# A change to a kernel

A Trainium2 kernel in raw Bass. Each change is traced through the code before it is run; then its result is given, and at the end why.

## The inputs

From the reference program:

~~~python
D_MODEL = 1024
BATCH = 1
SEQ = 512
DEPTH = 2
N_A_LAYERS = DEPTH // 2
N_B_LAYERS = DEPTH - N_A_LAYERS
HEAD_DIM = 64
RWKV_HEADS = D_MODEL // HEAD_DIM
D_DECAY_LORA = max(32, int(round(1.8 * D_MODEL ** 0.5 / 32)) * 32)
D_AAA_LORA = max(32, int(round(1.8 * D_MODEL ** 0.5 / 32)) * 32)
D_MV_LORA = max(32, int(round(1.3 * D_MODEL ** 0.5 / 32)) * 32)
D_GATE_LORA = max(32, int(round(0.6 * D_MODEL ** 0.8 / 32)) * 32)
GN_EPS = 64e-5
N_Q_HEADS = D_MODEL // HEAD_DIM
N_KV_HEADS = 2
GROUP = N_Q_HEADS // N_KV_HEADS
WINDOW = 128
BLOCK = WINDOW
FFN_DIM = 4 * D_MODEL
RMS_EPS = 1e-6
DEPTH_2 = 1
CTX_LEN = 256
GRID_W = 64
RET_W = D_MODEL // 2
RET_HEADS = 4
RET_HEAD_DIM = RET_W // RET_HEADS
FOURIER_W = D_MODEL - RET_W
FOURIER_GROUPS = 4
FOURIER_GROUP_DIM = FOURIER_W // FOURIER_GROUPS
MIX_W = RET_W + FOURIER_W
IN_W = 4 * RET_W + FOURIER_W
D_FF = ((8 * D_MODEL // 3 + 127) // 128) * 128
CONV_WIDTH = 3
CHUNK = 128
ROPE_BASE = 10000.0
NORM_EPS = 1e-6
def setup_inputs(seed=0):
    out = dict(first_inputs(seed))
    for name, value in second_inputs(seed + 1).items():
        if name != "x":
            out[name + "_2"] = value
    return out
def setup_inputs(seed=0):
    import zlib
    import numpy as np
    out = dict(_drawn_inputs(seed))
    spreads = {}
    factors = {'a_w1': 8.0,
     'a_w2': 8.0,
     'a_gn_g': 5.183,
     'a_gn_b': 4.317,
     'kv_norm': 8.0,
     'k_gain': 8.0,
     'b_q_gain': 8.0,
     'b_sinks': 96.64,
     'b_ada_2': 2.683,
     'g_mix_pre_2': 2.745,
     'g_mix_post_2': 17.422,
     'g_ffn_pre_2': 3.058,
     'g_ffn_post_2': 17.031,
     'conv_b_2': 25.625}
    for name, (base, spread) in spreads.items():
        noise = np.random.default_rng([zlib.crc32(name.encode()), seed]).standard_normal(out[name].shape)
        drawn = base * np.exp(spread * noise) if base else spread * noise
        out[name] = __import__('jax').numpy.asarray(drawn.astype(out[name].dtype))
    for name, factor in factors.items():
        out[name] = (out[name] * factor).astype(out[name].dtype)
    return out
~~~

## The kernel

This version passes the check below. Parts that the changes do not touch are left out, as marked.

~~~python
import math
from contextlib import ExitStack, contextmanager
import numpy as np
import concourse.bass as bass
from concourse import mybir
F32 = mybir.dt.float32
F32R = mybir.dt.float32r
ALU = mybir.AluOpType
ACT = mybir.ActivationFunctionType
AX = mybir.AxisListType
P = 128
C = 1024
CB = C // P
T = 512
# ... lines 15 to 44 left out
SQUARES = ["ident", "ones", "blk64", "rot", "gz", "gm", "lvl01", "lvl23", "lvl4id"]
SQ_AT = {n: i for i, n in enumerate(SQUARES)}
N_SQ = len(SQUARES)
# ... lines 48 to 53 left out
def constants():
    i = np.arange(P)
    t, s = i[:, None], i[None, :]
    sq = {
        "ident": t == s, "ones": np.ones((P, P)),
# ... lines 59 to 64 left out
    sq["gz"] = np.concatenate([upper_in, (tt // 2 == ss // 2) & upper], 1)
    sq["gm"] = np.concatenate([upper_in, upper], 1)
    sq["lvl01"], sq["lvl23"] = np.concatenate(level[0:2], 1), np.concatenate(level[2:4], 1)
    sq["lvl4id"] = np.concatenate([level[4], tt == ss], 1)
    squares = np.concatenate([np.asarray(sq[n], np.float32) for n in SQUARES], 1)
# ... lines 70 to 73 left out
    heads = np.concatenate([sel.reshape(P, 64), spread(np.ones((CB, P), np.float32)), centre], 1)
# ... lines 75 to 81 left out
    after = np.maximum(e, 0).astype(np.float32)
    before = np.maximum(-e, 0).astype(np.float32)
# ... lines 84 to 105 left out
        self.sem, self.name, self.book, self.n = sem, name, book, 0
# ... lines 107 to 135 left out
def program(nc, t, out, book):
    ctx = ExitStack()
    with ctx:
# ... lines 139 to 144 left out
        sqs = at("sqs", 2, [N_SQ * P])
# ... lines 146 to 157 left out
        def sq(name):
            return sqs[:, SQ_AT[name] * P:(SQ_AT[name] + 1) * P]
        def col(name, j=0):
            return vec[:, COLS[name] + j:COLS[name] + j + 1]
        PB = [ctx.enter_context(nc.psum_tensor(f"bank{i}", [P, 512], F32)) for i in range(8)]
        def sem(name):
            return ctx.enter_context(nc.semaphore(name))
# ... lines 165 to 178 left out
            for s in mine:
                s.begin()
            with eng.Fori(0, n) as i:
                yield Loop(name, i, units)
            for s in mine:
                s.end(name, n, units)
        w_raw = [sem(f"w_raw{s}") for s in range(SLOTS)]
        w_hi, w_lo = sem("w_hi"), sem("w_lo")
        phase = sem("phase")
        in_c, in_k, in_v, in_tri = sem("in_c"), sem("in_k"), sem("in_v"), sem("in_tri")
        in_ctx, rc_out, rc_in = sem("in_ctx"), sem("rc_out"), sem("rc_in")
        in_x = [sem(f"in_x{q}") for q in range(4)]
        spill, fill, in_g = sem("spill"), sem("fill"), sem("in_g")
        stored = sem("stored")
        phases = {"pe": 0, "act": 0, "dve": 0, "pool": 0, "sp": 0}
        def phase_done(who):
            phases[who] += 1
            return 4 * phases[who]
        def turn(v, loop):
            return v if loop is None else loop.i * loop.units + v
        lin, x_sum = STEP["pe_lin"], STEP["dve_mlp"]
        def used(u, loop):
            if loop is not None and u < loop.first:
                return lin.at(("used", u + loop.units), loop, ago=1)
            return lin.at(("used", u), loop)
        def turn_before(steps, key, tag, loop):
            if tag == "b":
                return steps.at(key("b"), loop, ago=1)
            last = ("last", key("b"))
            return steps.at(last if (steps.name, last) in book else key("b"))
# ... lines 209 to 215 stand in the diff
        UKV = UM0 + 64
        UQ = UKV + 4
        UBO = UQ + 8
        UM1 = UBO + 8
        UCTX = UM1 + 64
        UIN = UCTX + 8
        UOUT = UIN + 20
        UF = UOUT + 8
        UEND = UF + 66
        lambda8 = lambda n, kb, dt=F32: at(n, kb, [CB, T], dt)
        XT, SIGT = lambda8("XT", 64), at("SIGT", 64, [TB, C])
        H = at("H", 80, [CB, T + 1])
        now, shifted = (lambda kb: H[:, kb, 1:T + 1]), (lambda kb: H[:, kb, 0:T])
        V, KM = lambda8("V", 112), lambda8("KM", 128)
        G = lambda8("G", 144)
        RA = at("RA", 144, [2, CB, T])
        R, K_ = RA[:, 0], RA[:, 1]
        AA = lambda8("AA", 176)
        OMU = at("OMU", 9.5, [48])
        TRI = at("TRI", 6.75, [2 * (HC + 1)])
        NR = 3
        xmh = [at(f"xmh{i}", 192 + 2 * i, [T], F32R) for i in range(NR)]
        xml = [at(f"xml{i}", 192 + 6 + 2 * i, [T], F32R) for i in range(NR)]
        RS = at("RS", 204, [T])
        XM = [at(f"XM{i}", 96.25 + 2 * i, [T]) for i in range(NR)]
        lw1 = at("lw1", 112.25, [CB, LORA_W])
        la1 = at("la1", 114.25, [CB, LORA_A])
        lg1 = at("lg1", 116.25, [CB, LORA_G])
        lw2 = at("lw2", 121.25, [C])
        la2 = at("la2", 125.25, [C])
# ... lines 246 to 364 left out
        def four(name):
            return sq(name).unsqueeze(1).to_broadcast([P, 4, P])
        def half_of(name, n):
            return sq(name)[:, n * HC:(n + 1) * HC]
# ... lines 369 to 393 left out
            return m[rows_of(cb), cb // 4 * P:cb // 4 * P + P]
        def tok(j):
            return slice(j * HC, (j + 1) * HC)
        def head(h):
            return slice(HD * h, HD * h + HD)
        def quad(ap):
            return ap.rearrange("p (a b) -> p a b", a=4)
        def chunk(c):
            return slice(c * P, (c + 1) * P)
        rsp = nc.dram_tensor("rc_spill", (P, CTX), F32).ap()
        xsp = nc.dram_tensor("x_spill", (P, CB * T), F32).ap()
        gsp = nc.dram_tensor("g_spill", (P, CB * T), F32).ap()
        block = ctx.enter_context(nc.Block())
        w_rkv = t["a_w_rkv"]
        @block.sync
        def _(sp):
            def load(u, src, dst=None, loop=None):
                if u >= SLOTS:
                    sp.wait_ge(w_lo, turn(u - SLOTS + 1, loop))
                sp.dma_start(raw[u % SLOTS][:, :] if dst is None else dst(raw[u % SLOTS]), src).then_inc(w_raw[u % SLOTS], 16)
            def load_rkv(u):
                p, half, j = u // 8, u // 4 % 2, u % 4
                load(u, w_rkv[(1, 0, 2)[p], 2 * j * P:(2 * j + 2) * P, half * 512:half * 512 + 512].rearrange("(a p) n -> p a n", p=P),
                     dst=lambda r: r[:].rearrange("p (a n) -> p a n", a=2))
            for q in range(4):
                sp.dma_start(XT[:, 2 * q:2 * q + 2, :], t["x"][:, 2 * q:2 * q + 2, :]).then_inc(in_x[q], 16)
                if q == 0:
                    sp.dma_start(sqs[:, 0:2 * P], t["k_sq"][:, 0:2 * P]).then_inc(in_k, 16)
                if q == 1:
                    sp.dma_start(vec[:], t["vec"]).then_inc(in_v, 16)
            sp.dma_start(sqs[:, 2 * P:], t["k_sq"][:, 2 * P:]).then_inc(in_c, 16)
# ... lines 425 to 431 stand in the diff
            sp.dma_start(lg2b[:], t["a_g2"][P:2 * P, :]).then_inc(in_c, 16)
            sp.dma_start(lw2[:], t["a_w2"]).then_inc(in_c, 16)
            sp.dma_start(la2[:], t["a_a2"]).then_inc(in_c, 16)
            sp.dma_start(TRI[:], t["k_tri"]).then_inc(in_tri, 16)
            rows = lambda w, k, n0=0: w[k * P:(k + 1) * P, n0:n0 + 1024]
            for u in range(4):
                load_rkv(u)
            sp.wait_ge(STEP["act_lora"].sem, STEP["act_lora"].at(("out", CB - 1)))
            sp.dma_start(gsp.rearrange("p (a b) -> p a b", a=CB), G[:]).then_inc(spill, 16)
            sp.wait_ge(STEP["dve_prep"].sem, STEP["dve_prep"].at("rc"))
            sp.dma_start(rsp, RCF[:]).then_inc(rc_out, 16)
            for u in range(4, 24):
                load_rkv(u)
            sp.wait_ge(STEP["pe_rec"].sem, STEP["pe_rec"].at(("y", NCH // 2 - 2, 2 * CB - 1)))
            sp.dma_start(G2[:], gsp.rearrange("p (a b) -> p a b", a=CB)).then_inc(in_g, 16)
            for u in range(4):
                load(UWO + u, rows(t["a_wo"], u))
            sp.wait_ge(STEP["pe_rec"].sem, STEP["pe_rec"].at(("y", NCH // 2 - 1, 2 * CB - 1)))
            sp.dma_start(X[:], t["x"]).then_inc(fill, 16)
            for u in range(4, 8):
                load(UWO + u, rows(t["a_wo"], u))
            dmo = STEP["dve_mod"]
            def load_modulation(k, tag, n, lp):
                if k >= 4:
                    sp.wait_ge(dmo.sem, dmo.at(("sum", tag, k - 4), lp))
                elif tag == "a":
                    sp.wait_ge(dmo.sem, dmo.at("cpos"))
                else:
                    sp.wait_ge(dmo.sem, turn_before(dmo, lambda g: ("sum", g, k + 4), tag, lp))
                sp.dma_start(ADW[k % 4][:], t["w_ada_2"][k * P:(k + 1) * P, bass.ds(n * AC, AC)]).then_inc(in_mod[k % 4], 16)
            def load_turn(layer, u0, tag, n, lp):
# ... lines 463 to 481 left out
            sp.dma_start(CPOS[:], t["k_cpos"]).then_inc(in_a, 16)
            load_mlp(0, UM0, "mlp0")
            for j in range(4):
                load(UKV + j, t["w_kv"][2 * j * P:(2 * j + 2) * P, :].rearrange("(a p) n -> p a n", p=P),
                     dst=lambda r: r[:, 0:512].rearrange("p (a n) -> p a n", a=2))
            sp.dma_start(BAND[:], t["k_band"]).then_inc(in_c, 16)
            for u0, name in ((UQ, "b_wq"), (UBO, "b_wo")):
                for u in range(8):
                    half, j = u // 4, u % 4
                    load(u0 + u, t[name][2 * j * P:(2 * j + 2) * P, half * 512:half * 512 + 512].rearrange("(a p) n -> p a n", p=P),
                         dst=lambda r: r[:].rearrange("p (a n) -> p a n", a=2))
# ... lines 493 to 498 left out
            for dst, name in ((COS[:], "k_cos"), (SIN[:], "k_sin"), (RAMP[:], "k_ramp"), (AFT[:], "k_after"), (BEF[:], "k_before"),
                              (DFTC[:], "k_dftc"), (DFTL[:], "k_dftl")):
                sp.dma_start(dst, t[name]).then_inc(in_t, 16)
            for j in range(6, 16):
                load(UIN + j, rows(t["w_in_2"], j % 8, 1024 * (j // 8)))
            for j in range(4):
                load(UIN + 16 + j, t["w_in_2"][2 * j * P:(2 * j + 2) * P, 2048:2560].rearrange("(a p) n -> p a n", p=P),
                     dst=lambda r: r[:].rearrange("p (a n) -> p a n", a=2))
# ... lines 507 to 523 left out
        def _(act):
# ... lines 525 to 538 left out
            for kb in range(CB):
# ... lines 540 to 542 left out
                act.activation(SQ4[kb % 4][:], XT[:, kb, :], ACT.Square).then_inc(an.sem, an.step(("sq", "n0", kb)))
# ... lines 544 to 603 left out
                    act.wait_ge(lin.sem, lin.at(("bank", v // 8, m)))
# ... lines 605 to 642 left out
            def score_copies(j):
                for job, dst in ((2, LL[j % 4][:]), (5, VT[j % 4][:]), (6, KT[:, :, tok(j)]), (7, BT[:, :, tok(j)])):
                    act.wait_ge(STEP["pe_score"].sem, STEP["pe_score"].at((j, job)))
                    act.activation(dst, pairs(PB[job][:]), ACT.Copy).then_inc(at_.sem, at_.step((j, job)))
# ... lines 647 to 693 left out
            def gained_hi(name, dst, gain, kb):
                act.activation(dst[:, kb, :], X[:, kb, :], ACT.Copy, scale=1.0 if gain is None else col(gain, kb)).then_inc(an.sem, an.step(("hi", name, kb)))
            def square_of(name, kb, block_):
                if kb >= 4:
                    act.wait_ge(pn.sem, pn.at(("sum", name, kb - 4)))
                act.activation(SQ4[kb % 4][:], block_, ACT.Square).then_inc(an.sem, an.step(("sq", name, kb)))
# ... lines 700 to 704 left out
            def x_stats(name, prev, dst, gain, last_unit, order):
                for what, kb in order:
# ... lines 707 to 709 left out
                    else:
                        if kb == CB - 1:
                            act.wait_ge(lin.sem, used(last_unit, None))
                        gained_hi(name, dst, gain, kb)
# ... lines 714 to 768 left out
            act.dma_start(KD[0][HD:P, :], KD[0][0:HD, :]).then_inc(kdup, 16)
            act.dma_start(KD[1][0:HD, :], KD[1][HD:P, :]).then_inc(kdup, 16)
# ... lines 771 to 802 left out
                        act.wait_ge(da.sem, da.at(("to", p - 2)))
# ... lines 804 to 819 left out
            def modulated_hi(name, dst, tmp, shift, n=T, only=range(CB)):
                for kb in only:
                    act.wait_ge(dad.sem, dad.at(("t", name, kb)))
                    act.activation(dst[:, kb, :n], tmp[kb % 2][:, :n], ACT.Identity, bias=shift(kb)).then_inc(aad.sem, aad.step(("hi", name, kb)))
# ... lines 824 to 840 left out
                act.wait_ge(lin.sem, lin.at(("bank", "ctx", 2 * tb + 1)))
# ... lines 842 to 858 left out
                act.wait_ge(lin.sem, lin.at(("bank", "g", m)))
# ... lines 860 to 866 left out
            act.wait_ge(in_t, 112)
# ... lines 868 to 875 left out
                act.wait_ge(lin.sem, lin.at(("bank", "f", g)))
# ... lines 877 to 881 left out
            def ret_square(h):
                act.wait_ge(prt.sem, prt.at(("out", h)))
                act.activation(RSQ[:], PB[6][:], ACT.Square).then_inc(art.sem, art.step(("sq", h)))
# ... lines 885 to 911 left out
            def square_at(name, pos, block_):
# ... lines 913 to 915 left out
                act.activation(SQ4[pos % 4][:], block_, ACT.Square).then_inc(an.sem, an.step(("sq", name, kb)))
# ... lines 917 to 923 left out
                act.wait_ge(lin.sem, lin.at(("bank", "mx", m)))
# ... lines 925 to 943 left out
                        act.wait_ge(lin.sem, lin.at(("bank", name, q, 2 * j + hf), loop))
# ... lines 945 to 958 left out
                act.wait_ge(lin.sem, lin.at(("bank", "down", m)))
# ... lines 960 to 962 left out
        def _(dve):
# ... lines 964 to 1088 left out
            def score_masks(j):
                for job, dst, mask in ((0, GBZ[j % 4][:, 0:4, :], "gz"), (1, GBZ[j % 4][:, 4:8, :], "gz"),
                                       (3, GKM[j % 4][:, 0:4, :], "gm"), (4, GKM[j % 4][:, 4:8, :], "gm")):
                    dve.wait_ge(STEP["pe_score"].sem, STEP["pe_score"].at((j, job)))
                    dve.tensor_tensor(dst, quad(PB[job][:]), four(mask), ALU.mult).then_inc(ds.sem, ds.step((j, job)))
# ... lines 1094 to 1177 left out
                    dve.wait_ge(lin.sem, lin.at(("bank", stage, m), loop))
# ... lines 1179 to 1193 left out
            def decay_rates():
# ... lines 1195 to 1223 left out
                dve.wait_ge(in_a, 16)
# ... lines 1225 to 1257 left out
                        dve.wait_ge(lin.sem, lin.at(("bank", nm + "up", m), lp))
# ... lines 1259 to 1296 left out
            dve.wait_ge(dn.sem, k)
            dve.wait_ge(lin.sem, lin.at(("bank", "kv", 0)))
            dve.tensor_tensor(KF[:], PB[1][:], RS[:], ALU.mult).then_inc(dk.sem, dk.step("kf"))
            dve.wait_ge(lin.sem, lin.at(("bank", "kv", 1)))
            dve.tensor_tensor(VF[:], PB[2][:], RS[:], ALU.mult).then_inc(dk.sem, dk.step("vf"))
            split_lo(UQ + 3)
            dve.wait_ge(akv.sem, akv.at("kroot"))
            dve.reciprocal(RKN[:], RKN[:]).then_inc(dk.sem, dk.step("krs"))
            dve.wait_ge(dk.sem, dk.at("krs"))
            for j in range(2):
                dve.scalar_tensor_tensor(KD[j][head(j), :], KF[head(j), :], col("k_gain")[head(j), :], RKN[head(j), :], ALU.mult, ALU.mult).then_inc(dk.sem, dk.step("kn"))
            split_lo(UQ + 4)
            split_lo(UQ + 5)
            def queries(half):
                for cb in range(4 * half, 4 * half + 4):
                    dve.wait_ge(lin.sem, lin.at(("bank", "q", cb)))
                    dve.tensor_tensor(QF[:, cb, :], PB[(4, 0)[half] + cb % 4][:], RS[:], ALU.mult).then_inc(dk.sem, dk.step(("q", cb)))
            def query_scales(half):
                dve.wait_ge(akv.sem, akv.at(("qroot", half)))
                dve.reciprocal(QNI[:], QNI[:]).then_inc(dk.sem, dk.step(("qni", half)))
            def query_normed(cb):
                dve.wait_ge(pkv.sem, pkv.at(("qbc", cb // 4)))
                dve.wait_ge(akv.sem, akv.at(("qsq", cb)))
                dve.scalar_tensor_tensor(QF[:, cb, :], QF[:, cb, :], QG[:, cb:cb + 1], PB[(4, 0)[cb // 4] + cb % 4][:], ALU.mult, ALU.mult).then_inc(dk.sem, dk.step(("qn", cb)))
            queries(0)
            split_lo(UQ + 6)
            split_lo(UQ + 7)
            query_scales(0)
            split_lo(UBO)
            split_lo(UBO + 1)
            dve.wait_ge(dn.sem, dn.at("heads"))
# ... lines 1328 to 1334 stand in the diff
                if i < NT:
                    cb, n, p = i // 4, i % 4, i // 2
                    st = stats(p)
                    for par in range(2):
                        h, c = 2 * cb + par, 2 * (i % 2) + par
                        dve.wait_ge(pa.sem, pa.at(("s", i)))
                        if i >= 3:
                            dve.wait_ge(pa.sem, pa.at(("tr", i - 3)))
                        if p >= 4:
                            dve.wait_ge(pa.sem, pa.at(("bc", p - 4)))
                        dve.tensor_tensor_reduce(S1[i % 3][:, par * 256:(par + 1) * 256], PB[4 + par][:, 0:256], BAND[:, 1 if n else 0, :],
                                                 -(2.0 ** (-8.0 * (h + 1) / HEADS)), SINKM[:, h:h + 1], ALU.add, ALU.min, st[:, c:c + 1]).then_inc(
                            da.sem, da.step(("nm", i, par)))
                    if i % 2 == 1:
                        dve.wait_ge(da.sem, da.at(("nm", i, 1)))
                        both = vec[:, COLS["sinks"] + 2 * cb:COLS["sinks"] + 2 * cb + 2].unsqueeze(1).to_broadcast([P, 2, 2])
                        dve.tensor_tensor(st[:, 8:12].rearrange("p (a b) -> p a b", a=2), st[:, 0:4].rearrange("p (a b) -> p a b", a=2), both, ALU.add).then_inc(da.sem, da.step(("sink", p)))
                if i == 1:
                    query_scales(1)
                if 5 <= i <= 8:
                    query_normed(i - 1)
                if i % 2 == 0 and 2 <= i < NT + 2:
                    p = (i - 2) // 2
                    st = stats(p)
                    dve.wait_ge(aat.sem, aat.at(("exp", p)))
                    dve.tensor_tensor(st[:, 12:16], st[:, 4:8], st[:, 8:12], ALU.add).then_inc(da.sem, da.step(("den", p)))
                    dve.wait_ge(da.sem, da.at(("den", p)))
                    dve.reciprocal(st[:, 12:16], st[:, 12:16]).then_inc(da.sem, da.step(("rden", p)))
                if i % 2 == 1 and i >= 5:
                    p = (i - 5) // 2
                    dve.wait_ge(aat.sem, aat.at(("o", p)))
                    if p >= 2:
                        dve.wait_ge(da.sem, da.at(("ol", p - 2)))
                    dve.tensor_tensor(TO[p % 2][:], OR[p % 2][:], PB[7][:, 256:512], ALU.mult).then_inc(da.sem, da.step(("to", p)))
# ... lines 1369 to 1371 left out
                    dve.wait_ge(da.sem, da.at(("to", p)))
# ... lines 1373 to 1421 left out
            dve.wait_ge(in_t, 112)
# ... lines 1423 to 1440 left out
                dve.wait_ge(lin.sem, lin.at(("bank", "qk", m)))
# ... lines 1442 to 1447 left out
                dve.wait_ge(lin.sem, lin.at(("bank", "v", tb)))
# ... lines 1449 to 1469 left out
            def ret_gated(h):
                dve.wait_ge(art.sem, art.at(("sq", h)))
# ... lines 1472 to 1518 left out
            for m in range(CB):
                dve.wait_ge(an.sem, an.at(("sq", "mx", m)))
# ... lines 1521 to 1525 left out
            def add_normed(src, gain, bank, dst, blocks, steps, mark):
                for n, kb in enumerate(blocks):
                    dve.scalar_tensor_tensor(src[:, kb, :], src[:, kb, :], gain[:, kb:kb + 1], bank[:], ALU.mult, ALU.mult).then_inc(steps.sem, steps.step(("nx", mark, kb)))
                    if n >= BY_POOL:
                        dve.wait_ge(steps.sem, steps.at(("nx", mark, kb)))
                        dve.tensor_tensor(dst[:, kb, :], dst[:, kb, :], src[:, kb, :], ALU.add).then_inc(steps.sem, steps.step((mark, kb)))
# ... lines 1532 to 1565 left out
            split_run(UF + 44, NFB - 3)
            for m in DOWN:
                dve.wait_ge(an.sem, an.at(("sq", "fo", m)))
                dve.tensor_copy(FO[:, m, :], PB[m][:]).then_inc(dff.sem, dff.step(("fo", m)))
            token_rstd("fo")
            dve.wait_ge(fill, 32)
            add_normed(FO, GFP, PB[6], X2, DOWN, dff, "out")
        @block.tensor
        def _(pe):
            pn, pl = STEP["pe_norm"], STEP["pe_lora"]
            def sums4(name, bank, kbs):
                for kb in kbs:
                    g = kb % 4
                    pe.wait_ge(STEP["act_norm"].sem, STEP["act_norm"].at(("sq", name, kb)))
                    pe.matmul(bank[32 * g:32 * g + 32, :], sq("ones")[:, 0:32], SQ4[g][:], start=kb < 4, stop=kb >= 4).then_inc(pn.sem, pn.step(("sum", name, kb)))
            def total(name, bank):
                pe.wait_ge(STEP["act_norm"].sem, STEP["act_norm"].at(("part", name)))
                pe.matmul(bank[:], sq("ones"), PART[name][:], start=True, stop=True).then_inc(pn.sem, pn.step(("total", name)))
            def token_sum(name, columns, first, last, kb, buffer):
                if first:
                    pe.wait_ge(STEP["dve_norm"].sem, STEP["dve_norm"].at("zero"))
                    pe.matmul(columns[:, 0:TB], sq("ones"), ZERO.to_broadcast([P, TB]), start=True, stop=False)
                pe.wait_ge(STEP["act_norm"].sem, STEP["act_norm"].at(("sq", name, kb)))
                for tb in range(TB):
                    mm = pe.matmul(columns[:, tb:tb + 1], buffer[:, chunk(tb)], sq("ones")[:, 0:1], start=False, stop=last and tb == TB - 1)
                mm.then_inc(pn.sem, pn.step(("sum", name, kb)))
            def token_spread(name, bank):
                pe.wait_ge(STEP["dve_norm"].sem, STEP["dve_norm"].at(("rstd", name)))
                for tb in range(TB):
                    mm = pe.matmul(bank[:, chunk(tb)], RTOK[:, 1, tb:tb + 1].to_broadcast([P, P]), sq("ident"), start=True, stop=True)
                mm.then_inc(pn.sem, pn.step(("spread", name)))
            def idle_work(n, bank):
                for _ in range(n):
                    pe.matmul(bank[:], sq("ones"), sqs[:, 0:T], start=True, stop=True)
            def product(o, u, wc, xh, xl_, start, stop):
                w, r = whi[u % SLOTS], wlo[u % SLOTS]
                pe.matmul(o, w[:, wc], xh, start=start, stop=False)
                pe.matmul(o, w[:, wc], xl_, start=False, stop=False)
                return pe.matmul(o, r[:, wc], xh, start=False, stop=stop)
            def token_product(o, u, wc, xh, xl_, start, stop):
                w, r = whi[u % SLOTS], wlo[u % SLOTS]
                pe.matmul(o, xh, w[:, wc], start=start, stop=False)
                pe.matmul(o, xl_, w[:, wc], start=False, stop=False)
                return pe.matmul(o, xh, r[:, wc], start=False, stop=stop)
            pe.wait_ge(in_k, 16)
# ... lines 1611 to 1618 stand in the diff
                pe.matmul(PB[0][:], lg1[:, kb, 0:P], xl[kb][:], start=kb == 0, stop=kb == CB - 1)
                pe.matmul(PB[1][0:LORA_G - P, :], lg1[:, kb, P:LORA_G], xl[kb][:], start=kb == 0, stop=kb == CB - 1).then_inc(
                    pl.sem, pl.step(("used", kb), ("hid", "g")))
            for kb in range(CB):
# ... lines 1623 to 1628 stand in the diff
                pe.matmul(PB[2][0:LORA_W, :], lw1[:, kb, :], xl[n % CB][:], start=kb == 0, stop=kb == CB - 1)
                pe.matmul(PB[2][LORA_W:P, :], la1[:, kb, :], xl[(n + 1) % CB][:], start=kb == 0, stop=kb == CB - 1).then_inc(
                    pl.sem, pl.step(("used", n), ("used", n + 1), ("hid", "wa")))
            pe.wait_ge(STEP["dve_prep"].sem, STEP["dve_prep"].at("pad rows"))
            pe.wait_ge(al.sem, al.at("hidg"))
            for q in range(3 * CB):
                m, o = q % CB, PB[4 + q % 4][:]
                if q == CB + 4:
                    pe.wait_ge(al.sem, al.at("cpart"))
                    pe.matmul(PB[3][:, CTX:2 * CTX], sq("ones"), CPT[:], start=True, stop=True).then_inc(pl.sem, pl.step("ctotal"))
                if q == CB:
                    pe.wait_ge(al.sem, al.at("hidwa"))
                if q >= 4:
                    pe.wait_ge(al.sem, al.at(("out", q - 4)))
                if q < CB:
                    pe.matmul(o, lg2a[:, chunk(m)], hidg0[:], start=True, stop=False)
                    mm = pe.matmul(o, lg2b[:, chunk(m)], hidg1[:], start=False, stop=True)
                elif q < 2 * CB:
                    mm = pe.matmul(o, hidw[:, chunk(m // 2)], lw2[:, m % 2 * 512:m % 2 * 512 + 512], start=True, stop=True)
                else:
                    mm = pe.matmul(o, la2[:, chunk(m)], hida[:], start=True, stop=True)
                mm.then_inc(pl.sem, pl.step(("out", q)))
            pp, ps, pi, pt, pr, pg = (STEP["pe_" + n] for n in ("prep", "score", "inv", "tok", "rec", "gn"))
            aprep, dp = STEP["act_prep"], STEP["dve_prep"]
            def key_sum(i):
                if i == 0:
                    pe.wait_ge(al.sem, al.at(("out", 3 * CB - 1)))
                for q in range(4):
                    pe.wait_ge(aprep.sem, aprep.at(("ksq", 4 * i + q)))
                for q in range(4):
# ... lines 1659 to 1694 left out
                            lin.sem, lin.step(("bank", v // 8, m), ("turn", v), ("used", u)))
# ... lines 1696 to 1804 left out
                        n, cb = divmod(i - 2, CB)
                        j = 2 * g + n
                        pe.wait_ge(drc.sem, drc.at(("u", g, i - 2)))
                        if j < NCH - 1:
                            if i >= 4:
                                pe.wait_ge(drc.sem, drc.at(("s", 2 * g + (i - 4) // CB, (i - 4) % CB)))
                            for h in range(2):
                                pe.matmul(PB[4 + p][head(h), 0:HD], BT[head(h), cb, tok(j)], UB[p][head(h), :], start=True, stop=False)
                            for h in range(2):
                                mm = pe.matmul(PB[4 + p][head(h), 0:HD], KT[head(h), cb, tok(j)], VT[j % 4][head(h), cb, :], start=False, stop=True)
                            mm.then_inc(pr.sem, pr.step(("s", g, i - 2)))
                        if i >= 4:
                            pe.wait_ge(arc.sem, arc.at(("y", g, i - 4)))
                        for h in range(2):
                            pe.matmul(PB[6 + p][head(h), 0:HD], SM[j % 2][head(h), cb, :], RT[head(h), cb, tok(j)], start=True, stop=False)
                        for h in range(2):
                            pe.matmul(PB[6 + p][head(h), 0:HD], UB[p][head(h), :], GBZ[j % 4][head(h), cb, 0:HC], start=False, stop=False)
                        for h in range(2):
                            mm = pe.matmul(PB[6 + p][head(h), 0:HD], VT[j % 4][head(h), cb, :], GKM[j % 4][head(h), cb, 0:HC], start=False, stop=True)
                        mm.then_inc(pr.sem, pr.step(("y", g, i - 2)))
            for g in range(NCH // 2 + 1):
                for j in (2 * g, 2 * g + 1):
                    if j < NCH:
                        scores(j)
                if g > 0:
                    recurrence(g - 1)
                if g < NCH // 2:
                    inverse(g)
            pe.drain().then_inc(phase, 1)
            pe.wait_ge(phase, phase_done("pe"))
            for cb in range(CB):
                mm = pe.matmul(PB[7][rows_of(cb), :], sums_of(cb), KT[:, cb, :], start=cb < 4, stop=cb >= 4)
            mm.then_inc(pg.sem, pg.step("var"))
            dg = STEP["dve_gn"]
            idle_work(4, PB[0])
            pe.wait_ge(dg.sem, dg.at("gni"))
            for i in range(2):
                for q in range(4):
                    mm = pe.matmul(PB[4 * i + q][:], spread_of(selg, 4 * i + q), KNI[rows_of(q), :], start=True, stop=True)
                mm.then_inc(pg.sem, pg.step(("bc", i)))
            dmlp = STEP["dve_mlp"]
            def wide(u0, mh, ml, stage, loop=None, ready=None, free=None, zero=None, late=(), after=None, order=range(CB)):
                banks = [m for m in late if isinstance(m, int)]
                def block_(k, m):
                    if k == 0 and free is not None:
                        owner, value = (free[0], free[1](m)) if isinstance(free, tuple) else (free[m][0], free[m][0].at(free[m][1]))
                        pe.wait_ge(owner.sem, value)
                    if k == 0 and m == 0 and zero is not None:
                        pe.wait_ge(zero[0].sem, zero[0].at(zero[1], loop))
                    product(PB[m][:], u0 + k, chunk(m), mh[:, order[k], :], ml[:, order[k], :], k == 0, k == CB - 1).then_inc(
                        lin.sem, lin.step(("bank", stage, m), ("used", u0 + k)))
                for k in range(CB):
                    if ready is not None:
                        owner, what = ready if isinstance(ready, tuple) else ready[k]
                        pe.wait_ge(owner.sem, owner.at((*what, order[k] % 4 if isinstance(ready, list) else k), loop))
                    pe.wait_ge(w_lo, turn(u0 + k + 1, loop))
                    for m in (*range(1, CB), 0) if k == 0 and zero is not None else range(CB):
                        if not (k < 3 and m in banks):
                            block_(k, m)
                        if after is not None and (k, m) in after:
                            after[k, m]()
                    if k == 2:
                        for m in late:
                            if isinstance(m, int):
                                for k2 in range(3):
                                    block_(k2, m)
                            else:
                                m()
# ... lines 1873 to 1876 left out
            def mlp(layer, u0, name, prev):
                def rooted():
                    pe.wait_ge(STEP["act_norm"].sem, STEP["act_norm"].at(("root", name)))
                def work(tag, u, lp):
                    nm = name + tag
                    if tag == "a":
                        wide(u, inh, inl, nm + "up", lp, ready=(STEP["dve_norm"], ("lo", name)), free=(x_sum, lambda m: x_done(prev, m)),
                             late=(rooted, 0), after={(0, 7): lambda: sums4(name, PB[0], range(4)), (1, 7): lambda: sums4(name, PB[0], range(4, CB)),
                                                      (2, 4): lambda: total(name, PB[0])})
                    else:
                        wide(u, inh, inl, nm + "up", lp, free=(x_sum, lambda m: turn_before(x_sum, lambda g: ("x", name + g, m), tag, lp)))
                    evicted = (dmlp, lambda m: dmlp.at(("r", nm, m), lp))
                    if layer == 1:
                        pe.wait_ge(dmlp.sem, dmlp.at(("r", nm, 0), lp))
                        pe.wait_ge(dmo.sem, dmo.at(("sum", tag, CB - 1), lp))
                        for g in range(4):
                            part = ADS[0][:, g * T:g * T + T] if g < 3 else ADS[1][:]
                            mm = pe.matmul(PB[0][32 * g:32 * g + 32, :], sq("ones")[:, 0:32], part, start=True, stop=True)
                        mm.then_inc(pad.sem, pad.step(("rows", tag)))
                        def columns():
                            pe.wait_ge(aad.sem, aad.at(("rows", tag), lp))
                            for b in range(4):
                                mm = pe.matmul(PB[0][:, b:b + 13:4], ROWS[:, chunk(b)], sq("ident")[:, 0:P:32], start=True, stop=True)
                            mm.then_inc(pad.sem, pad.step(("columns", tag)))
                        wide(u + 8, hidh, hidl, nm, lp, ready=(dmlp, ("hl", nm)), free=evicted, zero=(dmo, ("columns", tag)), after={(0, 5): columns})
                    else:
                        wide(u + 8, hidh, hidl, nm, lp, ready=(dmlp, ("hl", nm)), free=evicted)
                work("a", u0, None)
                with turns(pe, "pe", name, 2, 16) as lp:
                    lp.first = u0 + 16
                    work("b", u0 + 16, lp)
                work("c", u0 + 48, None)
            pe.wait_ge(dg.sem, dg.at(("scaled", 0)))
            idle_work(3, PB[0])
            wide(UWO, inh, inl, "wo", ready=(dg, ("lo",)), free=(dg, lambda m: dg.at(("scaled", m))))
            mlp(0, UM0, "mlp0", "wo")
            pkv, dk = STEP["pe_kv"], STEP["dve_kv"]
            for j in range(4):
                pe.wait_ge(w_lo, UKV + j + 1)
                for a in range(2):
                    kb = 2 * j + a
                    pe.wait_ge(STEP["dve_norm"].sem, STEP["dve_norm"].at(("lo", "kv", kb)))
                    if kb == 7:
                        total("kv", PB[0])
                    for m in range(2):
                        product(PB[1 + m][:], UKV + j, slice(a * 256 + m * P, a * 256 + (m + 1) * P), inh[:, kb, :], inl[:, kb, :], kb == 0, kb == 7).then_inc(
                            lin.sem, lin.step(("bank", "kv", m), ("used", UKV + j)))
                if j in (1, 2):
                    sums4("kv", PB[0], range(4 * j - 4, 4 * j))
            pa, aat, da, akv = STEP["pe_att"], STEP["act_att"], STEP["dve_att"], STEP["act_kv"]
            def half_block(stage, u0, bank, m, kb, mh, ml):
                c, u = kb % 2 * 512 + m % 4 * P, u0 + kb // 2
                product(PB[bank][:], u, slice(c, c + P), mh[:, kb, :], ml[:, kb, :], kb == 0, kb == CB - 1).then_inc(
                    lin.sem, lin.step(("bank", stage, m), ("used", u)))
            def key_value():
                pe.wait_ge(akv.sem, akv.at("ksq"))
                pe.matmul(PB[3][:], sq("blk64"), KSQR[:], start=True, stop=True).then_inc(pkv.sem, pkv.step("kmean"))
                pe.wait_ge(dk.sem, dk.at("vf"))
                pe.wait_ge(STEP["act_norm"].sem, STEP["act_norm"].at(("root", "kv")))
                for n in range(TB):
                    mm = pe.transpose(PB[0][:, chunk(n)], VF[:, chunk(n)], sq("ident"))
                mm.then_inc(pkv.sem, pkv.step("vt"))
            def query_sums(half):
                for cb in range(4 * half, 4 * half + 4):
                    pe.wait_ge(akv.sem, akv.at(("qsq", cb)))
                for cb in range(4 * half, 4 * half + 4):
                    mm = pe.matmul(PB[0 if half else 4][rows_of(cb), :], sums_of(cb), SQ4[cb % 4][:], start=True, stop=True)
# ... lines 1944 to 1962 left out
            pe.wait_ge(kdup, 32)
            pe.wait_ge(dk.sem, dk.at("kn"))
            NT = 32
            for i in range(NT + 4):
# ... lines 1967 to 1987 left out
                if 2 <= i < NT + 2:
# ... lines 1989 to 1994 left out
                    for j in range(4):
                        mm = pe.transpose(PB[6][:, chunk(j)], S1[k % 3][:, chunk(j)], sq("ident"))
# ... lines 1997 to 2005 left out
                if i >= 4 and i % 2 == 0:
# ... lines 2007 to 2009 left out
                    pe.wait_ge(*((da.sem, da.at(("to", p - 1))) if p else (dk.sem, dk.at(("qn", 3)))))
# ... lines 2011 to 2019 left out
                    for half in range(2):
                        for par in range(2):
                            c = 12 + 2 * half + par
                            mm = pe.matmul(PB[7][head(par), 256 + half * P:256 + half * P + P], st[:, c:c + 1].to_broadcast([P, HD]), sq("ident"), start=True, stop=True)
# ... lines 2024 to 2035 left out
            pe.wait_ge(da.sem, da.at(("to", 15)))
# ... lines 2037 to 2049 left out
                            lin.sem, lin.step(("bank", "ctx", 2 * tb + hf), ("used", UCTX + k)))
# ... lines 2051 to 2075 left out
                        lin.sem, lin.step(("bank", "v", tb)))
# ... lines 2077 to 2080 left out
                        lin.sem, lin.step(("bank", "g", m), ("used", UIN + 8 + k)))
# ... lines 2082 to 2089 left out
                            lin.sem, lin.step(("bank", "f", g), ("used", UIN + 16 + j)))
# ... lines 2091 to 2130 left out
            def ret_sum(h):
                pe.wait_ge(art.sem, art.at(("sq", h)))
                if h >= 1:
                    pe.wait_ge(drt.sem, drt.at(("n", h - 1)))
                for tb in range(TB):
                    mm = pe.matmul(PB[7][:, tb:tb + 1], RSQ[:, chunk(tb)], sq("ones")[:, 0:1], start=True, stop=True)
                mm.then_inc(prt.sem, prt.step(("sum", h)))
            def ret_spread(h):
                pe.wait_ge(drt.sem, drt.at(("rstd", h)))
                for tb in range(TB):
                    mm = pe.matmul(PB[7][:, chunk(tb)], RN[:, 1, tb:tb + 1].to_broadcast([P, P]), sq("ident"), start=True, stop=True)
                mm.then_inc(prt.sem, prt.step(("bc", h)))
            pe.wait_ge(in_t, 112)
# ... lines 2144 to 2146 left out
                channels(h)
                ret_scores(h, 2)
                inside(h, 0)
                if h >= 1:
                    ret_sum(h - 1)
                tokens(h)
                if h >= 1:
                    ret_spread(h - 1)
                ret_scores(h, 3)
                inside(h, 1)
                inside(h, 2)
                inside(h, 3)
                across(h)
            def sums_round(name, bank, first, free=None):
                if free is not None:
                    pe.wait_ge(free[0].sem, free[0].at(free[1]))
                for pos in range(first, first + 4):
                    kb, g = STAT_ORDER[name][pos], pos % 4
                    pe.wait_ge(STEP["act_norm"].sem, STEP["act_norm"].at(("sq", name, kb)))
                    pe.matmul(bank[32 * g:32 * g + 32, :], sq("ones")[:, 0:32], SQ4[g][:], start=pos < 4, stop=pos >= 4).then_inc(pn.sem, pn.step(("sum", name, kb)))
            def token_scales(name, columns, bank, free):
                pe.wait_ge(free[0].sem, free[0].at(free[1]))
                pe.wait_ge(STEP["act_norm"].sem, STEP["act_norm"].at(("part", name)))
                for tb in range(TB):
                    mm = pe.matmul(columns[:, tb:tb + 1], PARTS[:, chunk(tb)], sq("ones")[:, 0:1], start=True, stop=True)
                mm.then_inc(pn.sem, pn.step(("total", name)))
                token_spread(name, bank)
            h = RH - 1
            taken = {0: (af, ("ab", h, 0)), 1: (af, ("ab", h, 1)), 2: (df, ("lo", h)), 6: (drt, ("gated", h)), 7: (drt, ("n", h))}
            taken.update({SCORE_BANK(h, sb): (drt, ("p", h, sb)) for sb in range(1, 4)})
            wide(UOUT, inh, inl, "mx", ready=[(df, ("lo",))] * 4 + [(drt, ("lo",))] * 4, free=taken, order=(4, 5, 6, 7, 0, 1, 2, 3),
                 late=(6, 7), after={(0, 0): lambda: ret_sum(h), (0, 5): lambda: ret_spread(h), (7, 5): lambda: sums_round("mx", PB[0], 0, (drt, ("mx", 0)))})
            sums_round("mx", PB[0], 4)
            token_scales("mx", PB[1], PB[2], (drt, ("mx", 7)))
            idle_work(3, PB[7])
            for pos, kb in enumerate(ADDED):
                token_sum("fp", PB[3], pos == 0, pos == CB - 1, kb, SQ4[pos % 4])
            token_spread("fp", PB[5])
            idle_work(2, PB[7])
            def up_pass(s):
                for k2 in range(4):
                    pe.wait_ge(w_lo, turn(s.u0 + k2 + 1, s.loop))
                    for a in range(2):
                        for m in range(4):
                            kb, c = 2 * k2 + a, a * 512 + (m % 2) * 256 + (m // 2) * P
                            if m == 0 and s.freed is None:
                                pe.wait_ge(dad.sem, dad.at(("lo", "fp", kb)))
                            if kb == 0 and s.freed is not None:
                                pe.wait_ge(dff.sem, prior(dff, "cv", s.freed, m))
                            product(PB[4 * s.q + m][:], s.u0 + k2, slice(c, c + P), inh[:, kb, :], inl[:, kb, :], kb == 0, kb == 7).then_inc(
                                lin.sem, lin.step(("bank", s.name, s.q, m), ("used", s.u0 + k2)))
            up_passes(pe, "pe", lambda *a: None, up_pass)
            for k in range(NFB):
                if k == 0:
                    pe.wait_ge(dff.sem, dff.at(("last", ("lo", "up", 1, 1))))
                if k >= NFB - 2:
                    pe.wait_ge(dff.sem, dff.at(("lo", "up1", 0, k - NFB + 2)))
                pe.wait_ge(w_lo, UF + 44 + k + 1)
                for m in DOWN:
                    if k == 0:
                        pe.wait_ge(dff.sem, dff.at(("last", ("cv", "up", 1, m - 4)) if m >= 4 else ("cv", "up1", 0, m)))
                    product(PB[m][:], UF + 44 + k, chunk(m), GH[:, k * T:(k + 1) * T], GL[:, k * T:(k + 1) * T], k == 0, k == NFB - 1).then_inc(
                        lin.sem, lin.step(("bank", "down", m), ("used", UF + 44 + k)))
                    if k == NFB - 1 and m == 2:
                        sums_round("fo", PB[4], 0, (dff, ("fo", 4)))
            sums_round("fo", PB[4], 4)
            token_scales("fo", PB[5], PB[6], (dff, ("fo", 7)))
        @block.gpsimd
        def _(pool):
            pz = STEP["pool_prep"]
            pool.drain().then_inc(phase, 1)
            pool.wait_ge(phase, phase_done("pool"))
            pc = STEP["pool_score"]
# ... lines 2220 to 2256 left out
            def add_normed(src, dst, blocks, steps, mark):
                for kb in blocks:
                    pool.wait_ge(steps.sem, steps.at(("nx", mark, kb)))
                    pool.tensor_tensor(dst[:, kb, :], dst[:, kb, :], src[:, kb, :], ALU.add).then_inc(prs.sem, prs.step((mark, kb)))
            add_normed(MX, X, range(BY_POOL), STEP["dve_ret"], "x")
            add_normed(FO, X2, DOWN[:BY_POOL], STEP["dve_ffn"], "out")
INPUTS = ["a_w_rkv", "a_wo", "mlp_w1", "mlp_w2", "w_kv", "b_wq", "b_wo", "a_w1", "a_w2", "a_a1", "a_a2", "a_g1", "a_g2",
          "w_ada_2", "w_in_2", "w_out_2", "w_up_2", "w_down_2", "ctx"]
def layout(x, a):
# ... lines 2266 to 2288 left out
    for n in ("a_wo", "b_wq", "b_wo", "a_w1", "a_w2", "a_a1", "a_a2", "a_g1", "a_g2", "w_ada_2", "w_in_2", "w_out_2", "w_up_2", "w_down_2"):
# ... lines 2290 to 2320 left out
~~~

## The check

Each version is built for the chip and then run in the instruction-level simulator with its race detector on. The run must end, and the outputs must be finite and agree with the reference within bounds. A version can fail by a data race, a semaphore race, a deadlock, NaN or inf, wrong values, a read of memory that it has not written, or a refusal by the build. The simulator fills memory that was never written with NaN and refuses most reads of bytes that still belong to an earlier tile.

## Change 1, to the kernel above

~~~diff
--- before.py
+++ after.py
@@ -209,7 +209,7 @@
         def x_done(stage, m):
             key = ("x", stage, m)
             return x_sum.at(("last", key) if ("dve_mlp", ("last", key)) in book else key)
-        kdup, in_a, in_t = sem("kdup"), sem("in_a"), sem("in_t")
+        kdup, in_a, in_t, in_g1 = sem("kdup"), sem("in_a"), sem("in_t"), sem("in_g1")
         swapped = [sem("q_swapped"), sem("k_swapped")]
         in_mod = [sem(f"in_mod{i}") for i in range(4)]
         UR, UWO, UM0 = 0, 24, 32
@@ -425,7 +425,7 @@
             sp.dma_start(heads[:], t["k_heads"]).then_inc(in_c, 16)
             sp.dma_start(selg[:], t["gn_sel"]).then_inc(in_c, 16)
             for dst, name in ((lg1, "a_g1"), (lw1, "a_w1"), (la1, "a_a1")):
-                sp.dma_start(dst[:], t[name].rearrange("(a p) n -> p a n", p=P)).then_inc(in_c, 16)
+                sp.dma_start(dst[:], t[name].rearrange("(a p) n -> p a n", p=P)).then_inc(in_g1 if name == "a_g1" else in_c, 16)
                 if name == "a_g1":
                     sp.dma_start(CXF[:], t["ctx"]).then_inc(in_ctx, 16)
             sp.dma_start(lg2a[:], t["a_g2"][0:P, :]).then_inc(in_c, 16)
@@ -1328,7 +1328,7 @@
             for cb in range(4):
                 query_normed(cb)
             queries(1)
-            dve.wait_ge(in_c, 16 * 11)
+            dve.wait_ge(in_c, 16 * 10)
             NT = 32
             SPLIT_AT = {2: UBO + 2, 3: UBO + 3, 17: UBO + 4, 25: UBO + 5, 33: UBO + 6}
             for i in range(NT + 5):
@@ -1611,8 +1611,8 @@
             for kb in range(CB):
                 token_sum("n0", PB[7], kb == 0, kb == CB - 1, kb, SQ4[kb % 4])
             token_spread("n0", PB[6])
-            pe.wait_ge(in_c, 16 * 10)
             idle_work(2, PB[4])
+            pe.wait_ge(in_g1, 16)
             dl, al = STEP["dve_lora"], STEP["act_lora"]
             for kb in range(CB):
                 pe.wait_ge(dl.sem, dl.at(("x", kb)))
@@ -1623,6 +1623,7 @@
                 pe.wait_ge(al.sem, al.at(("csq", kb)))
                 g = kb % 4
                 pe.matmul(PB[3][32 * g:32 * g + 32, 0:CTX], sq("ones")[:, 0:32], CSQ[kb][:], start=kb < 4, stop=kb >= 4).then_inc(pl.sem, pl.step(("csum", kb)))
+            pe.wait_ge(in_c, 16 * 9)
             for kb in range(CB):
                 n = CB + 2 * kb
                 pe.wait_ge(dl.sem, dl.at(("x", n + 1)))
~~~

### Trace

1. Hunks in order.
 - Hunk 1 adds semaphore `in_g1`.
 - Hunk 2 makes the `lg1` load increment `in_g1` instead of `in_c`.
 - Hunk 3 lowers the DVE wait before the attention loop from `16 * 11` to `16 * 10`.
 - Hunk 4 on PE drops `wait_ge(in_c, 16 * 10)` ahead of `idle_work(2, PB[4])` and puts `wait_ge(in_g1, 16)` after it.
 - Hunk 5 adds `pe.wait_ge(in_c, 16 * 9)` before the `lw1`/`la1` loop.

2. Count of `in_c`. The printed increments on the sync queue are `sqs[:, 2 * P:]`, `heads`, `selg`, `lg1`, `lw1`, `la1`, `lg2a`, `lg2b`, `lw2`, `la2`, then much later `BAND`. That is ten before `BAND` and eleven with it. Without `lg1` it is nine and ten, so totals of 144 and 160 match the new waits exactly. Neither wait can starve. Any wait on `in_c` in left-out lines cannot be seen.

3. Can the `BAND` increment meet the 144 wait early? `BAND` is issued after `load_mlp(0, UM0, "mlp0")`, and earlier the sync queue waits on `STEP["act_lora"].at(("out", CB - 1))`. That step follows PE's `("out", q)` matmuls, which stand after the 144 wait in PE's order. So only the nine loads can fill that wait. `in_g1` has one increment of 16 and one wait of 16: clean.

4. The g1 loop. At `kb` = 0, 3 and 7 it reads `lg1[:, kb, ...]` and `xl[kb]`. `lg1` is covered by `in_g1` at 16, which the Trainium skill gives as the point at which all data of a DMA has landed. `xl[kb]` is covered by the `dl` wait. The `csum` matmuls read `sq("ones")[:, 0:32]` and `CSQ[kb]`; the latter has the `("csq", kb)` wait. `lw1` and `la1` are read only after the 144 wait, and so are `lg2a`, `lg2b`, `lw2` and `la2`. These reads are covered.

5. Operands ahead of the new `in_c` wait. `sq("ones")` sits at `SQ_AT` 1, so columns 128:256. `sq("ident")` sits at 0:128. Both are in `sqs[:, 0:2 * P]`, loaded with `in_k`, and PE does `pe.wait_ge(in_k, 16)` first. So `token_sum` and `token_spread` are covered.

6. What does the moved `idle_work(2, PB[4])` read? Its body is `pe.matmul(bank[:], sq("ones"), sqs[:, 0:T], start=True, stop=True)`. With `T = 512` and `P = 128`, the moving operand is columns 0:512: `ident`, `ones`, `blk64` and `rot`. Columns 256:512 are written by `sp.dma_start(sqs[:, 2 * P:], ...).then_inc(in_c, 16)`, not by the `in_k` load. Before the change, PE held `in_c` at 160 first. Now only `in_k` has been waited on directly.

7. Could another wait order that DMA before the two matmuls? Up to there PE waits on `in_k`, on `act_norm` `("sq", "n0", kb)`, on `dve_norm` `"zero"` and on `("rstd", "n0")`. The squares read `XT[:, kb, :]`, which arrives under `in_x`. The rest of `sqs` is issued after all four `XT` loads on the same queue, so completion of those says nothing about it; the Trainium skill says completion is not FIFO per issuing engine. A partial wait on `in_c` inside left-out ACT or DVE lines would be a possible cover. Nothing printed gives one, and the statistics chain needs none of the later squares. `in_g1` now stands after the idle work.

8. Does it matter that the result is discarded? `PB[4]` is rewritten later with `start=True` by the `("out", q)` products, so finite values would not suffer. The unordered access itself remains: PE reads `sqs[:, 256:512]` while the DMA may be writing it. If the DMA were late, the columns would be unwritten NaN. The transfer is 128 × 3.5 KiB, queued behind the input, while PE first goes through eight sums, a root and a spread, so the data has probably landed by then. The lack of ordering holds on every schedule.

9. Weighing. The counts agree and the weight reads are covered. The fault is the idle matmuls reading the second half of `sqs[:, 0:T]` without any printed wait on its load. The race detector is expected to report that DMA write against the PE read; an unwritten read is the timing-dependent alternative. A hidden transitive wait is the only route to a pass.

Verdict before the run: it fails with a data race (chance of passing: 8 in 100).

### Result

The version failed with a data race.

~~~text
RaceCondition: Single-core race (core 0)
READ(sqs_50) without proper synchronization with prior op WRITE(sqs_50) that updates in_c to 16, but this READ only waited on in_c >= 0. The prior op is SDMA packets on HWDGE queue of SP (qSPDynamicHW) engines 0,1,2,3,4,5,6,7,8,9,10,11,12,13,14,15 (#6 on engine 0).
Prior Instruction I-305 :  SP DMACopy out=[dt.float32@sqs_50_set+256:[[1152, 128], [1, 896]]] in=[dt.float32@in_k_sq_set+256:[[1152, 128], [1, 896]]] queue=qSPDynamicHW mode=Copy oob_is_err=True cce_op=AluOpType.bypass single_packet=False ant_dge_precooked=True  update:S[in_c]+=16
Current Instruction I-8014 :  PE Matmult out=[dt.float32@bank4_set:[[512, 128], [1, 512]]] in=[dt.float32@sqs_50_set:[[1152, 128], [1, 512]], dt.float32@sqs_50_set+128:[[1152, 128], [1, 128]]] start_tensor_calc=True stop_tensor_calc=True tile_size=(128, 128) tile_position=(0, 0) 
~~~

## Trying a fix

Steps 6 and 7 found it. The message's `sqs_50_set+256`, 896 columns wide, is the `sqs[:, 2 * P:]` load; `bank4_set` with a 512-column moving operand is `idle_work(2, PB[4])`. `in_c >= 0` confirms that no hidden wait covers it. The repair confines idle reads to `in_k` columns.

~~~diff
--- before.py
+++ after.py
@@ -1596,6 +1596,6 @@
                 mm.then_inc(pn.sem, pn.step(("spread", name)))
             def idle_work(n, bank):
-                for _ in range(n):
-                    pe.matmul(bank[:], sq("ones"), sqs[:, 0:T], start=True, stop=True)
+                for _ in range(2 * n):
+                    pe.matmul(bank[:, 0:2 * P], sq("ones"), sqs[:, 0:2 * P], start=True, stop=True)
             def product(o, u, wc, xh, xl_, start, stop):
                 w, r = whi[u % SLOTS], wlo[u % SLOTS]
~~~

Both operands now lie in columns 0:256, which the `in_k` wait covers, and the idle work stays ahead of `in_g1`. Twice as many matmuls stream the same total of columns, and the printed products that reuse these banks start afresh. No count changes. The remaining risk is a left-out `in_c` wait or a left-out reader that relied on PE's earlier wait, which this race may have hidden. Chance of passing: 86 in 100.

The patched version passed the check.

The run confirms that the race is gone and that no second fault shows; it was not run on a chip. The patch cures the fault: the idle reads end inside the columns that PE has waited for, and the early idle work stays. Each call issues twice the matmuls, at the later calls too, which stand behind the 144 wait and needed no mending.

## Why change 1 failed

The rule is from the Trainium skill's DMA page: a DMA's data has landed once its full increment has arrived, and completion is not FIFO per issuing engine. Before the change, `pe.wait_ge(in_c, 16 * 10)` ahead of `idle_work(2, PB[4])` protected the read.

On a chip the unordered read would be real, but nothing printed uses its product: the first `("out", q)` matmul writes all of `PB[4]` with `start=True`, which the PSUM page says overwrites. Wrong outputs there are unlikely (not run).

The trace in hindsight. The verdict was right, and step 6 decided it by expanding the operand of `idle_work`. Steps 2 and 5 hold. Step 7 left open a cover in the left-out ACT or DVE lines; the message showed that there was none. Its "partial wait on `in_c`" would have been no cover in any case: other loads that share `in_c` can fill a partial count, so on `in_c` only the full count of nine loads would do. Step 8's guess that the data has probably landed is a timing estimate that no run shows; its point about `PB[4]` agrees with the code. The patched version's pass fits the counts of step 2.

To carry over. When a wait is moved or dropped, expand the full operand slices of every instruction that loses its cover, filler work included. Match each range to a remaining wait, direct or through another engine, that orders the access after the DMA that brings the data, even if the result is discarded.
